# A change to a kernel

A Trainium2 kernel in Tile. Each change is traced through the code before it is run; then its result is given, and at the end why.

## The inputs

From the reference program:

~~~python
D_MODEL = 1024
BATCH = 1
SEQ = 1024
DEPTH = 1
DEC_BATCH = 1
DEC_SEQ = 64
PAST_LEN = 128
CHUNK = 64
EPS = 1e-6
ROPE_THETA = 10000.0
N_HEADS_A = 8
N_KV_A = 2
GROUP_A = N_HEADS_A // N_KV_A
HD_A = 64
D_ATT_A = N_HEADS_A * HD_A
D_KV_A = N_KV_A * HD_A
N_IDX_HEADS = 8
D_IDX = 32
D_QIDX = N_IDX_HEADS * D_IDX
IDX_SCALE = (N_IDX_HEADS * D_IDX) ** -0.5
TOPK_MAX = 256
Q_BLOCK = 128
POOL_WINDOWS = (2, 4, 8, 16)
N_POOL_GROUPS = 4
POOL_GROUP = 128
D_POOL = N_POOL_GROUPS * POOL_GROUP
POOL_HIST = 15
N_MEM = 256
N_HEADS_M = 4
HD_M = 128
D_MEM_ATT = N_HEADS_M * HD_M
N_BRANCH = 3
D_FF = -(-(8 * D_MODEL) // (3 * 256)) * 256
IN_WIDTHS = (D_ATT_A, D_KV_A, D_KV_A, D_QIDX, D_IDX, N_IDX_HEADS, D_POOL, D_MEM_ATT, N_BRANCH * D_MODEL)
D_IN = D_ATT_A + 2 * D_KV_A + D_QIDX + D_IDX + N_IDX_HEADS + D_POOL + D_MEM_ATT + N_BRANCH * D_MODEL
kernel_name = 'hybrid_dsa_pool_memory_streaming_step'
_drawn_inputs = setup_inputs
def setup_inputs(seed: int = 0) -> dict:
    key = jax.random.key(seed)
    ks = jax.random.split(key, 32)
    f32 = jnp.float32
    L = DEPTH
    def nrm(k, shape, scale):
        return jax.random.normal(k, shape, f32) * scale
    def gain(k, shape):
        return 1.0 + 0.1 * jax.random.normal(k, shape, f32)
    return {
        'x_prompt': nrm(ks[0], (BATCH, SEQ, D_MODEL), 1.0),
        'x_sample': nrm(ks[1], (DEC_BATCH, DEC_SEQ, D_MODEL), 1.0),
        'mem_prompt': nrm(ks[2], (BATCH, N_MEM, D_MODEL), 1.0),
        'cache_a_k': nrm(ks[3], (L, DEC_BATCH, PAST_LEN, N_KV_A, HD_A), 1.0),
        'cache_a_v': nrm(ks[4], (L, DEC_BATCH, PAST_LEN, N_KV_A, HD_A), 1.0),
        'cache_idx_k': nrm(ks[5], (L, DEC_BATCH, PAST_LEN, D_IDX), 1.0),
        'cache_pool': nrm(ks[6], (L, DEC_BATCH, POOL_HIST, D_POOL), 1.0),
        'cache_mem_k': nrm(ks[7], (L, DEC_BATCH, N_MEM, N_HEADS_M, HD_M), 1.0),
        'cache_mem_v': nrm(ks[8], (L, DEC_BATCH, N_MEM, N_HEADS_M, HD_M), 1.0),
        'g_mix': gain(ks[9], (L, D_MODEL)),
        'w_in': nrm(ks[10], (L, D_MODEL, D_IN), D_MODEL ** -0.5),
        'g_qa': gain(ks[11], (L, HD_A)),
        'g_ka': gain(ks[12], (L, HD_A)),
        'g_kidx': gain(ks[13], (L, D_IDX)),
        'g_qm': gain(ks[14], (L, HD_M)),
        'g_mem': gain(ks[15], (L, D_MODEL)),
        'w_mem_kv': nrm(ks[16], (L, D_MODEL, 2 * D_MEM_ATT), D_MODEL ** -0.5),
        'g_km': gain(ks[17], (L, HD_M)),
        'w_pool': nrm(ks[18], (L, N_POOL_GROUPS, POOL_GROUP, POOL_GROUP), POOL_GROUP ** -0.5),
        's_pool': gain(ks[19], (L, D_POOL)),
        'w_oa': nrm(ks[20], (L, D_ATT_A, D_MODEL), D_ATT_A ** -0.5),
        'w_ob': nrm(ks[21], (L, D_POOL, D_MODEL), D_POOL ** -0.5),
        'w_om': nrm(ks[22], (L, D_MEM_ATT, D_MODEL), D_MEM_ATT ** -0.5),
        'w_out': nrm(ks[23], (L, D_MODEL, D_MODEL), D_MODEL ** -0.5),
        'g_ffn': gain(ks[24], (L, D_MODEL)),
        'w_gate': nrm(ks[25], (L, D_MODEL, D_FF), D_MODEL ** -0.5),
        'w_up': nrm(ks[26], (L, D_MODEL, D_FF), D_MODEL ** -0.5),
        'w_down': nrm(ks[27], (L, D_FF, D_MODEL), D_FF ** -0.5),
    }
def setup_inputs(seed=0):
    import zlib
    import numpy as np
    out = dict(_drawn_inputs(seed))
    spreads = {}
    factors = {'g_qa': 4.926, 'g_qm': 8.0}
    for name, (base, spread) in spreads.items():
        noise = np.random.default_rng([zlib.crc32(name.encode()), seed]).standard_normal(out[name].shape)
        drawn = base * np.exp(spread * noise) if base else spread * noise
        out[name] = jnp.asarray(drawn.astype(out[name].dtype))
    for name, factor in factors.items():
        out[name] = (out[name] * factor).astype(out[name].dtype)
    return out
~~~

## The kernel

This version passes the check below. Parts that the changes do not touch are left out, as marked.

~~~python
from contextlib import ExitStack, nullcontext
import concourse.bass as bass
import concourse.tile as tile
from concourse import mybir
from concourse._compat import with_exitstack
from concourse.masks import make_identity
F32 = mybir.dt.float32
F32R = mybir.dt.float32r
AF = mybir.ActivationFunctionType
OP = mybir.AluOpType
AX = mybir.AxisListType
PSUM = bass.MemoryType.PSUM
DRAM = bass.MemoryType.DRAM
D = 1024
KT = D // 128
# ... lines 16 to 18 left out
T = SEQ + DEC
NB = 9
TS = [(b * 128, min(128, T - b * 128)) for b in range(NB)]
CH = [(0, 364), (364, 362), (726, 362)]
FCH = [(0, 256), (256, 256), (512, 256), (768, 320)]
OCH = [(0, 384), (384, 384), (768, 320)]
SETS = [(0, 512), (512, 576)]
ACH = [(0, 384), (384, 352), (736, 352)]
# ... lines 27 to 42 left out
def encoder_step(ctx: ExitStack, tc: tile.TileContext, a: dict, o: list):
    nc = tc.nc
    V, A, G, PE, SP = nc.vector, nc.scalar, nc.gpsimd, nc.tensor, nc.sync
    const = ctx.enter_context(tc.tile_pool(name="const", bufs=1))
    wp = ctx.enter_context(tc.tile_pool(name="wp", bufs=1))
    wl = ctx.enter_context(tc.tile_pool(name="wl", bufs=1))
    dram = ctx.enter_context(tc.tile_pool(name="dram", bufs=1, space=DRAM))
# ... lines 50 to 62 left out
        SP.dma_start(dst, bass.AP(tensor=src.tensor, offset=src.offset + off, ap=[[0, 128], [1, n]]))
# ... lines 64 to 73 left out
        return V.tensor_tensor(lo, src, hi.bitcast(F32), op=OP.subtract)
# ... lines 75 to 82 left out
    def split_tiles():
        return [wl.tile([128, 1024], F32R, name=nm, tag=nm, bufs=2) for nm in ("whi", "wlo")]
    def wblock(src, shape, raw=None, hl_=None):
        n = 1
        for s in shape:
            n *= s
        letters = "abc"[:len(shape)]
        pat = f"p ({' '.join(letters)}) -> p {' '.join(letters)}"
        kw = {l: s for l, s in zip(letters, shape)}
        raw = (raw_tile() if raw is None else raw)[:, :n]
        hi, lo = [t[:, :n] for t in (hl_ or split_tiles())]
        if src is not None:
            SP.dma_start(raw.rearrange(pat, **kw), src)
        round_hi(hi, raw)
        lo_of(lo, raw, hi)
        return hi.rearrange(pat, **kw), lo.rearrange(pat, **kw)
    def matmul3(ps, pairs, low_last=False):
        prods = [[(lh, rh), (lh, rl), (ll, rh)] for lh, ll, rh, rl in pairs]
        if low_last:
            prods = [[q for p in prods for q in p[:2]], [p[2] for p in prods]]
        prods = [q for p in prods for q in p]
        for i, (l, r) in enumerate(prods):
            PE.matmul(ps, l, r, start=i == 0, stop=i == len(prods) - 1)
    def rstd(r, ss, inv):
        G.tensor_scalar(r, ss, inv, EPS, op0=OP.mult, op1=OP.add)
        return G.tensor_tensor(r, r, mhalf[:r.shape[0], :r.shape[1]], op=OP.pow)
    def transpose_split(src, n, hi, lo):
# ... lines 110 to 116 left out
        return h_.ins, l_.ins, t_.ins
# ... lines 118 to 125 left out
    def rope(pool, out, src, n, heads, hd, C, S):
# ... lines 127 to 133 left out
        V.tensor_tensor(out, t1, t2, op=OP.add)
    def token_major(w, b, n_out):
        t0, n = TS[b]
        ps = mm()[:n, :n_out]
        matmul3(ps, [(hh[:, k, t0:t0 + n], hl[:, k, t0:t0 + n], w[0][:, k], w[1][k]) for k in range(KT)])
        return ps
    def tm_weights(pool, src, n, given=None):
# ... lines 141 to 146 left out
        for k0 in range(0, KT, step):
            k1 = min(KT, k0 + step)
            raw = wp.tile([128, 1024], F32, name="raw", tag="raw", bufs=3)[:, :(k1 - k0) * n]
            raw = raw.rearrange("p (k j) -> p k j", j=n)
            SP.dma_start(raw, src[:, k0:k1])
            round_hi(hi[:, k0:k1], raw)
            if given:
                lo_of(lo[k0 // step], raw, hi[:, k0:k1])
            else:
                lo_of(lo_all[:, k0:k1], raw, hi[:, k0:k1])
# ... lines 157 to 160 left out
        c = chunks_of(n)
        return ps.rearrange("p (c x) -> p c x", x=512)[:, :len(c), :c[0][1]]
    def as_view(t, n):
        return t.rearrange("p (c x) -> p c x", x=chunks_of(n)[0][1])
    side_m = dram.tile([KT, 2, 128, T], F32, name="side_m")
    side_a = dram.tile([KT, 2, 128, T], F32, name="side_a")
    gate_b = dram.tile([KT, 128, T], F32, name="gate_b")
    q_a = dram.tile([T, 512], F32, name="q_a")
    q_m = dram.tile([T, 512], F32, name="q_m")
    k_t = dram.tile([128, 2, 2, SEQ + PAST + DEC], F32, name="k_t")
# ... lines 171 to 177 stand in the diff
        return wp.tile([128, 1024], F32, name="raw", tag="raw", bufs=3)
    def head_norm(pool, ps, n, heads, hd, out):
        junk = pool.tile([128, 128], F32, name="hjunk", tag="hjunk", bufs=1)
        ss = pool.tile([128, heads], F32, name="hss", tag="hss", bufs=2)
        for h in range(heads):
            A.activation(junk[:n, :hd], ps[:, h * hd:(h + 1) * hd], AF.Square, accum_out=ss[:n, h:h + 1])
        r = pool.tile([128, heads], F32, name="hr", tag="hr", bufs=2)
        rstd(r[:n], ss[:n], 1.0 / hd)
        pv = ps.rearrange("p (h d) -> p h d", h=heads)
        V.tensor_tensor(out, pv, r[:n, :, None].to_broadcast([n, heads, hd]), op=OP.mult)
    def gate_block(w, xh_, xl_, ps, low_last=False):
# ... lines 189 to 197 left out
    def fraw():
        return fil.tile([128, 1024], F32, name="fraw", tag="fraw", bufs=1)
    def fgate(f):
        return wblock(a["w_gates"][f], (KT, 128), fraw())
    def fps(cn):
        return psum[0].tile([128, 512], F32, name="fl", tag="fl", bufs=n_fl[0])[:, :cn]
    def fsig(w, c0, cn, low_last=False):
        ps = fps(cn)
        gate_block(w, hh[:, :, c0:c0 + cn], hl[:, :, c0:c0 + cn], ps, low_last)
        sg = fil.tile([128, 384], F32, name="fsg", tag="fsg", bufs=FSG + FPT)[:, :cn]
        A.activation(sg, ps, AF.Tanh, scale=0.5)
# ... lines 209 to 212 left out
    with tc.tile_pool(name="xphase", bufs=1) as xp:
# ... lines 214 to 220 left out
        SP.dma_start(grow, bass.AP(tensor=a["g_mix"].tensor, offset=a["g_mix"].offset, ap=[[D, 1], [1, D]]))
        one_row = xp.tile([1, 128], F32, name="one_row")
        V.memset(one_row, 1.0)
        for c in (0, 512):
            ps = mm()
            gm_mm = PE.matmul(ps, one_row, grow[:, c:c + 512], start=True, stop=True).ins
            V.tensor_copy(gmix[:, c:c + 512], ps)
        with tc.issue_after(gm_mm):
            for _ in range(4):
                PE.matmul(spin, ident_r, wide_r, start=True, stop=True)
        for b in range(NB):
            t0, n = TS[b]
            xt = raw_tile() if b in (3, 4) else xp.tile([128, D], F32, name="xt", tag="xt", bufs=3)
            ldx.append(SP.dma_start(xt[:n], xrows(b)).ins)
            if b == 2:
                raws = [fraw(), raw_tile()]
                for f, raw in zip((8, 9), raws):
                    SP.dma_start(raw.rearrange("p (k j) -> p k j", k=KT), a["w_gates"][f])
                first.extend(split_tiles() for _ in raws)
                with tc.issue_after(sc_):
                    for (hi, lo), raw in zip(first, raws):
                        G.tensor_scalar(hi, raw, 1.0, 1.0, op0=OP.mult, op1=OP.mult)
            junk = xp.tile([128, D], F16, name="xjunk", tag="xjunk", bufs=1)
            ss = xp.tile([128, 1], F32, name="ss", tag="ss", bufs=3)
            with tc.issue_after(his[b - 2] if b < 5 else his[b - 3]) if b > 2 else nullcontext():
# ... lines 246 to 248 left out
            with tc.issue_after(wlo8) if b == 3 else tc.issue_after(lows[5 if b == 8 else b // 2 * 2 - 1]) if b > 1 else nullcontext():
                sc_ = V.scalar_tensor_tensor(xt[:n], xt[:n], r[:n], gmix[:n], op0=OP.mult, op1=OP.mult).ins
            if b in (2, 3):
                with tc.issue_after(sc_):
                    (hi, lo), raw = first[b - 2], raws[b - 2]
                    wlo8 = lo_of(lo, raw, hi).ins
            for l, k in zip((his, lows, trs), transpose_split(xt, n, hh[:, :, t0:t0 + n], hl[:, :, t0:t0 + n])):
                l.append(k)
            if b == 0:
                for _ in range(3):
                    PE.matmul(spin, ident_r, hh[:, 0:4, t0:t0 + n], start=True, stop=True)
    first[:] = [[t.rearrange("p (k j) -> p k j", k=KT) for t in w] for w in first]
    with tc.issue_after(ldx[-1]):
# ... lines 262 to 264 left out
    V.tensor_scalar(spool_c, spool_c, 0.5, None, op0=OP.mult)
    if True:
# ... lines 267 to 269 left out
        for k in (ldx[4], lows[7]):
            idx_c.enter_context(tc.issue_after(k))
# ... lines 272 to 287 left out
        with tc.issue_after(ldx[4]):
            SP.dma_start(ck, a["cache_idx_k"])
        ck_c = ExitStack()
        for k in (his[5], lows[5]):
            ck_c.enter_context(tc.issue_after(k))
# ... lines 293 to 328 left out
        def idx_scores(b, qt, wv):
# ... lines 330 to 332 left out
            for h in range(HI):
# ... lines 334 to 336 left out
                    PE.matmul(ps[:n, :cn], qt[:, h, :n], kstack[:, k0 + c:k0 + c + cn], start=True, stop=True)
                    A.activation(rl[:n, c:c + cn], ps[:n, :cn], AF.Relu)
                if h == 0:
                    V.tensor_scalar(score[b][:n], rl[:n, :nk], wv[:n, 0:1], None, op0=OP.mult)
                else:
                    s_ = V.scalar_tensor_tensor(score[b][:n], rl[:n, :nk], wv[:n, h:h + 1], score[b][:n],
                                                op0=OP.mult, op1=OP.add).ins
            return s_
        def prepare(i):
            raw = prep.tile([128, 1024], F32, name="praw", tag="praw", bufs=2)
# ... lines 347 to 353 stand in the diff
                SP.dma_start(w_pre[i, j], t.bitcast(F32))
# ... lines 355 to 360 stand in the diff
            if 0 <= b - 1 < NB:
                tq[b - 1] = idx_trans(b - 1, *pj[b - 1])
# ... lines 363 to 370 stand in the diff
        gmem = mp.tile([128, D], F32, name="gmem")
        bcast_row(gmem, a["g_mem"], 0, D)
        gkm = mp.tile([128, 128], F32, name="gkm")
        bcast_row(gkm, a["g_km"], 0, 128)
        mh = mp.tile([128, KT, 256], F32R, name="mh")
        ml = mp.tile([128, KT, 256], F32R, name="ml")
        for i in range(2):
            xt = raw_tile()
            SP.dma_start(xt, a["mem_prompt"][i * 128:(i + 1) * 128])
            h = row_norm(mp, xt, 128, gmem)
            transpose_split(h, 128, mh[:, :, i * 128:(i + 1) * 128], ml[:, :, i * 128:(i + 1) * 128])
        for c in range(4):
            w = tm_weights(mp, a["w_mem_kv"][c], 256)
            for i in range(2):
                ts = slice(i * 128, (i + 1) * 128)
                ps = mm()[:, :256]
                matmul3(ps, [(mh[:, k, ts], ml[:, k, ts], w[0][:, k], w[1][k]) for k in range(KT)])
# ... lines 388 to 390 left out
                if c < 2:
                    head_norm(mp, ps, 128, 2, 128, kv)
                    V.tensor_tensor(kv, kv, gkm[:, None, :].to_broadcast([128, 2, 128]), op=OP.mult)
                    SP.dma_start(o[6][ts, cs], kf)
                    SP.dma_start(mem_k[ts, cs], kf)
                else:
                    A.copy(kf, ps)
                    SP.dma_start(o[7][ts, cs], kf)
                    SP.dma_start(mem_v[ts, cs], kf)
    bp_c = tc.tile_pool(name="bmix", bufs=1)
    bp = bp_c.__enter__()
    bh = bp.tile([128, 4, T], F32R, name="bh")
    bl = bp.tile([128, 4, T], F32R, name="bl")
    if True:
# ... lines 405 to 413 left out
        if True:
# ... lines 415 to 430 left out
            def pooled(g, ph, pl):
                for c0, cn in CH:
                    c1 = c0 + cn
                    ps = mm()[:, :cn]
                    matmul3(ps, [(pwh[:, g], pwl[:, g], ph[:, c0:c1], pl[:, c0:c1])])
                    A.activation(bh[:, g, c0:c1], ps, AF.Copy, scale=spool_c[:, g:g + 1])
                    V.scalar_tensor_tensor(bl[:, g, c0:c1], ps, spool_c[:, g:g + 1], bh[:, g, c0:c1].bitcast(F32),
                                           op0=OP.mult, op1=OP.subtract)
            wait = []
            for g, win in enumerate(WINDOWS):
                wh, wlo = wblock(a["w_ub"][g], (KT, 128), None, ub_tiles())
# ... lines 442 to 444 left out
                for c0, cn in CH:
# ... lines 446 to 451 left out
                if wait:
                    pooled(*wait.pop())
# ... lines 454 to 461 left out
                while step < win:
                    nxt = pp.tile([128, E_], F32, name="pw", tag="pw", bufs=2)
                    for d0 in range(0, E_, PIECE):
                        e0, e1 = max(d0, 2 * step - 1), min(d0 + PIECE, E_)
                        G.tensor_tensor(nxt[:, e0:e1], cur[:, e0:e1], cur[:, e0 - step:e1 - step], op=OP.add)
# ... lines 467 to 476 left out
                wait.append((g, ph, pl))
    with tc.tile_pool(name="qm", bufs=1) as tp:
        for half in range(2):
            given = (pp.tile([128, KT, 256], F32R, name="qmhi", tag="ub", bufs=1),
                     [pp.tile([128, E_], F32R, name="qmlo", tag="pw", bufs=2)[:, :1024].rearrange("p (k j) -> p k j", j=256)
                      for _ in range(2)])
            w = tm_weights(tp, a["w_qm"][half], 256, given)
            for b in range(NB):
                if half == 0 and b == 4:
                    pooled(*wait.pop())
# ... lines 487 to 493 left out
    with tc.tile_pool(name="qa", bufs=1) as qp:
# ... lines 495 to 548 left out
            vf = kr[:n, 2:].rearrange("p h d -> p (h d)")
            SP.dma_start(o[2][t0:t0 + n] if b < 8 else o[8], kf)
            SP.dma_start(o[3][t0:t0 + n] if b < 8 else o[9], vf)
            SP.dma_start(v_a[t0:t0 + n], vf)
            kd = key_split(kr[:n, :2], n)
            if last:
                keys_t(*last)
            last = (kd, n, t0 if b < 8 else SEQ + PAST)
        keys_t(*last)
    def fill_gate(base, dst, f0=0, f1=KT):
        for f in range(f0, f1):
# ... lines 560 to 570 stand in the diff
                ps = fps(cn)
# ... lines 572 to 596 stand in the diff
    for c0, cn in FCH:
        xh_, xl_ = hh[:, :, c0:c0 + cn], hl[:, :, c0:c0 + cn]
        pss = [fps(cn) for _ in first]
        for j, (s, x_) in enumerate(((0, xh_), (0, xl_), (1, xh_))):
            with tc.issue_after(trs[c0 // 128 + 3]) if j == 2 and c0 < 768 else nullcontext():
                for w, ps in zip(first, pss):
                    for k in range(KT):
                        PE.matmul(ps, w[s][:, k], x_[:, k], start=j == 0 and k == 0, stop=j == 2 and k == KT - 1)
        for f, ps in enumerate(pss):
# ... lines 606 to 611 stand in the diff
    MS = 128 ** -0.5
    if True:
        moh, mol = bh, bl
        gp_c = tc.tile_pool(name="gp", bufs=1)
        gp = gp_c.__enter__()
        with tc.tile_pool(name="matw", bufs=1) as mp:
            def mem_softmax(ps, n):
                pv = ps[:n].rearrange("p (h m) -> p h m", h=2)
                mx = mp.tile([128, 2], F32, name="mx", tag="mx", bufs=3)[:n]
                V.tensor_reduce(mx, pv, axis=AX.X, op=OP.max)
# ... lines 622 to 653 left out
            for half in range(2):
# ... lines 655 to 678 left out
                def values_of(t, ex, pp_):
# ... lines 680 to 696 left out
                    ts = slice((t - 1) * 128, (t + 1) * 128)
                    A.copy(moh[:, hs2, ts], pv)
                    lo_of(mol[:, hs2, ts], pv, moh[:, hs2, ts])
                def sample(t):
# ... lines 701 to 705 left out
                    if t == 2:
# ... lines 707 to 709 left out
                        sm_.append(qs)
                    if t == 4:
# ... lines 712 to 715 left out
                        sm_.append(mem_softmax(lg, 64))
                    if t == 6:
# ... lines 718 to 720 left out
                        sm_.append(pT)
# ... lines 722 to 739 left out
    rest = [(f, ci) for f in range(KT) for ci in (1, 0)]
    fill_gate(0, side_a[:, 0], 0, 8)
    for _ in range(1):
        fill_om(*rest.pop(0))
    kv_c = tc.tile_pool(name="kvp", bufs=1)
    kT = kv_c.__enter__().tile([128, 2, 2, SEQ + PAST + DEC], F32R, name="kT")
    def load_keys(c0, c1):
        SP.dma_start(kT[:, :, :, c0:c1].bitcast(F32), k_t[:, :, :, c0:c1])
# ... lines 748 to 759 left out
        ps = mm(F32R)
# ... lines 761 to 766 left out
    def select(tag, tiles, on_act):
        ns = len(tiles)
        def small(name, dt=F32):
            return hpool.tile([128, ns], dt, name=f"{name}_{tag}")
# ... lines 771 to 775 left out
        cols = [(j, b, TS[b][1], nkey[b], 256 if b < 8 else 48) for j, b in enumerate(tiles)]
# ... lines 777 to 787 left out
        def count(bias, scale=None):
            for j, b, n, nk, k in cols:
                sc = score[b][:n]
                bj = 0.0 if bias is None else bias[:n, j:j + 1]
                sj = ssum[:n, j:j + 1]
                if on_act:
                    A.activation(junk[:n, :nk], sc, AF.Sign, bias=bj,
                                 scale=1.0 if scale is None else scale[:n, j:j + 1], accum_out=sj)
                else:
                    V.tensor_scalar(junk[:n, :nk], sc, bj, None, op0=OP.is_ge, op1=OP.add, accum_out=sj)
# ... lines 798 to 800 left out
        V.tensor_tensor(sgn, ssum, cut0, op=OP.is_ge)
        V.tensor_scalar(sgn, sgn, 2.0, -1.0, op0=OP.mult, op1=OP.add)
        V.tensor_tensor(cuta, sgn, cuta, op=OP.mult)
        V.tensor_tensor(cuta, cuta, cutb, op=OP.add)
# ... lines 805 to 812 left out
        if on_act:
# ... lines 814 to 816 left out
            V.tensor_scalar(cand, cand, 1, None, op0=OP.add)
# ... lines 818 to 820 left out
            V.tensor_tensor(shi, shi, hit, op=OP.add)
            V.scalar_tensor_tensor(cand, shi, 16, cand, op0=OP.logical_shift_left, op1=OP.bitwise_or)
            for j, b, n, nk, k in cols:
                V.tensor_scalar(snk[:, j:j + 1], cuta[:, j:j + 1], 0.5, (1 + nk) / 2.0, op0=OP.mult, op1=OP.add)
                signed(b, n, j)
                V.tensor_scalar(junk[:n, :nk], score[b][:n], cand[:n, j:j + 1].bitcast(F32), None,
                                op0=OP.is_ge, op1=OP.add, accum_out=ssum[:n, j:j + 1])
# ... lines 828 to 830 left out
        V.tensor_tensor(thr, tbit.bitcast(F32), sgn, op=OP.mult)
        V.memset(rank, 0.0)
        for j, b, n, nk, k in cols:
# ... lines 834 to 839 left out
            V.tensor_tensor(s, s, above, op=OP.add)
        for bit in range(10, -1, -1):
            if on_act:
                V.tensor_scalar(step, rank, -1.0, 0.5 - 2.0 ** bit, op0=OP.mult, op1=OP.add)
            else:
                V.tensor_scalar(step, rank, 2.0 ** bit, None, op0=OP.add)
            count(step)
            V.tensor_tensor(got, ssum, cut0, op=OP.is_ge)
            V.scalar_tensor_tensor(rank, got, 2.0 ** bit, rank, op0=OP.mult, op1=OP.add)
# ... lines 849 to 862 left out
    aoh, aol = bh, bl
    ORDER = (0, 2, 1, 3)
    HELD = (0, 1, 2, 6, 7, 8)
    a_held = []
    with tc.tile_pool(name="att", bufs=1, side="right") as ap_:
        def wide(name):
            return ap_.tile([128, 1024], F32, name=name, tag="pr", bufs=11)
        vf = [wide("vf").rearrange("p (b c) -> p b c", c=128) for _ in range(2)]
# ... lines 871 to 879 left out
        def queries_t(b):
# ... lines 881 to 885 left out
            if b == BLOCKS[1]:
                with tc.issue_after(ld.ins):
                    load_keys(384, 768)
                    load_keys(768, SEQ + PAST + DEC)
            qs = ap_.tile([128, HA, 2, HDA], F32R, name="qs", tag="qs", bufs=1)
            split_queries(qs, q, n, G)
            ps = tr(F32R)
            for h in range(HA):
                PE.transpose(ps[:, h * 128:h * 128 + n], qs[:n, h].rearrange("p s d -> p (s d)"), ident_r[:n, :n])
            qT = ap_.tile([128, HA, 128], F32R, name="qT", tag="qT", bufs=2)
            A.copy(qT[:, :, :n], ps.rearrange("p (h t) -> p h t", h=HA)[:, :, :n])
            return qT
        def softmax(b, kv, qT):
# ... lines 899 to 904 stand in the diff
                    if nk > 512:
                        lg = tr()
                    elif g in (0, 1):
                        lp = tr()
                        lg = lp[:, :512]
                    else:
                        lg = lp[:, 512:]
                    for i, (c, cn) in enumerate(chunks_of(nk)):
                        for s in range(2):
# ... lines 914 to 919 stand in the diff
                        share = 2 if nk > 256 else 4
                        if len(probs) % share == 0:
                            packed = wide("pr").rearrange("p (h t) -> p h t", h=share)
                        pr = packed[:n, len(probs) % share, :nk]
                    mx = ap_.tile([128, 1], F32, name="mx", tag="mx", bufs=4)[:n]
                    V.tensor_tensor_reduce(as_view(pr, nk), bank_view(lg, nk)[:n], as_view(score[b][:n], nk),
                                           scale=1.0, scalar=3.4e38, op0=OP.add, op1=OP.min, accum_out=mx)
                    A.activation(pr, pr, AF.Exp, bias=mx, scale=-1.0, accum_out=sm[:, len(probs):len(probs) + 1])
                    probs.append(pr)
                V.reciprocal(sm, sm)
                for j, pr in enumerate(probs):
                    G.tensor_scalar(pr, pr, sm[:, j:j + 1], 0.5, op0=OP.mult, op1=OP.mult)
                return probs
        def values(b, kv, probs):
# ... lines 934 to 936 left out
            if True:
                acc = psum[0].tile([128, 512], F32, name="acc", tag="acc", bufs=1)[:, :4 * n]
                nj = len(blocks)
                steps.clear()
                for ji, (c, cn, vi) in enumerate(blocks):
                    pt = mm() if rest or ji % 3 != 2 else fps(512)
                    for i in range(4):
                        t_ = PE.transpose(pt[:cn, i * n:(i + 1) * n], probs[i][:, c:c + cn], ident[:n, :n])
                    steps.append(t_.ins)
# ... lines 946 to 950 left out
                    for i, r in enumerate((ph, pl)):
                        m_ = PE.matmul(acc, vv, r, start=ji == 0 and i == 0, stop=ji == nj - 1 and i == 1)
                    steps.append(m_.ins)
# ... lines 954 to 958 left out
                av = held_of(b, cs) if b in HELD else ot
                V.tensor_tensor(av[0:64], acc[0:64, 0], ot[0:64], op=OP.add)
                V.tensor_tensor(av[64:128], acc[64:128, 1], ot[64:128], op=OP.add)
                if b not in HELD:
                    halves_of(av, cs, t0, n, V if b == BLOCKS[-1] else G)
        def held_of(b, cs):
            h0 = 128 * HELD.index(b)
            return a_held[0][:, cs, h0:h0 + TS[b][1]]
        def halves_of(av, cs, t0, n, eng):
            A.copy(aoh[:, cs, t0:t0 + n], av)
            eng.tensor_tensor(aol[:, cs, t0:t0 + n], av, aoh[:, cs, t0:t0 + n].bitcast(F32), op=OP.subtract)
# ... lines 970 to 979 stand in the diff
                probs = softmax(b, kv, qT)
                if not todo:
                    split_values()
                elif not a_held:
# ... lines 984 to 996 stand in the diff
    def merge(f, c0, cn, gt, pin, ps, after=None):
        c1 = c0 + cn
        if f % 2 == 0 and (f, c0) in FIRST:
            oa_w[f // 2] = prepared(4 + f // 2)
        ow = oa_w[f // 2]
        with tc.issue_after(after) if after else nullcontext():
            matmul3(ps, [(ow[0][:, f % 2, k], ow[1][:, f % 2, k], aoh[:, k, c0:c1], aol[:, k, c0:c1]) for k in range(4)])
        V.scalar_tensor_tensor(gt, gt, 1.0, ps, op0=OP.add, op1=OP.mult)
        V.tensor_tensor(pin, pin, gt, op=OP.add)
    oa_w, early_pin = {}, []
    FIRST = [(f, 0) for f in range(0, KT, 2)]
    for f in range(4):
        gt, pin = merge_bufs(side_a, f, 0, ACH[0][1])
        merge(f, *ACH[0], gt, pin, tr()[:, :ACH[0][1]], (None, last_lm[0], steps[2], steps[-1])[f])
        early_pin.append(pin)
# ... lines 1012 to 1020 left out
    y_d = dram.tile([KT, 128, T], F32, name="y_d")
    mix_c, mixed = [], []
    for i in (1, 0):
# ... lines 1024 to 1027 left out
        mix_c.append(tc.tile_pool(name=f"mix{i}", bufs=1, side="right"))
# ... lines 1029 to 1038 left out
    def keep_mixed(f, c0, cn, pin):
        for i, (t0, n) in enumerate(SETS):
            b0, b1 = max(c0, t0), min(c0 + cn, t0 + n)
            if b0 < b1:
                part, d = pin[:, b0 - c0:b1 - c0], slice(b0 - t0, b1 - t0)
# ... lines 1044 to 1046 left out
    for f in range(KT):
        sides = row.tile([128, 2, T - W1], F32, name="side", tag="side", bufs=3)
        ld = SP.dma_start(sides, side_a[f, :, :, W1:].rearrange("s p t -> p s t")).ins
        if f < len(early_pin):
            keep_mixed(f, *ACH[0], early_pin[f])
        else:
            gt, pin = merge_bufs(side_a, f, *ACH[0])
            merge(f, *ACH[0], gt, pin, mm()[:, :W1])
            keep_mixed(f, *ACH[0], pin)
        for c0, cn in ACH[1:]:
            gt, pin = sides[:, 0, c0 - W1:c0 - W1 + cn], sides[:, 1, c0 - W1:c0 - W1 + cn]
            merge(f, c0, cn, gt, pin, mm()[:, :cn])
            keep_mixed(f, c0, cn, pin)
        if f >= 4:
            with tc.issue_after(ld):
# ... lines 1062 to 1071 left out
    wlo_d = dram.tile([KT, 128, 1024], F32, name="wlo_d")
    w_ld = []
    def out_weights(i, f):
        raw = raw_tile()
        hi, lo = split_tiles()
        w_ld[:] = [SP.dma_start(raw.rearrange("p (k j) -> p k j", k=KT), a["w_out"][f]).ins]
        if i == 0:
            round_hi(hi, raw)
            lo_of(lo, raw, hi)
            SP.dma_start(wlo_d[f], lo.bitcast(F32))
        else:
            SP.dma_start(lo.bitcast(F32), wlo_d[f])
            round_hi(hi, raw)
        return [t.rearrange("p (k j) -> p k j", k=KT) for t in (hi, lo)]
    def out_proj(i, between={}):
# ... lines 1087 to 1090 left out
        for f in range(KT):
            wo = ahead.pop()
            if f + 1 < KT:
                ahead.append(out_weights(i, f + 1))
            if i == 0:
                with tc.issue_after(ld), tc.issue_after(w_ld[0]):
# ... lines 1097 to 1099 left out
            for c0, cn in ([(t0, n)] if n <= 512 else halves(i)):
                c1, d0, d1 = c0 + cn, c0 - t0, c0 - t0 + cn
                ps = mm()[:, :cn]
                gate_block(wo, mixed[i][0][:, :, d0:d1], mixed[i][1][:, :, d0:d1], ps)
                V.tensor_tensor(y[:, f, d0:d1], ps, y[:, f, d0:d1], op=OP.add)
                SP.dma_start(y_d[f, :, c0:c1], y[:, f, d0:d1])
                if f == 0:
                    A.activation(sq[:, d0:d1], y[:, f, d0:d1], AF.Square)
                else:
                    s2 = y0p.tile([128, 576], F32, name="s2", tag="s2", bufs=1)[:, d0:d1]
                    A.activation(s2, y[:, f, d0:d1], AF.Square)
                    G.tensor_tensor(sq[:, d0:d1], sq[:, d0:d1], s2, op=OP.add)
        return sq
    def norm_stat(i, sq):
# ... lines 1114 to 1116 left out
        for j, s in enumerate(starts):
            PE.matmul(pc[:, j:j + 1], sq[:, s:s + 128], ones[:, :1], start=True, stop=True)
        r = yp.tile([128, 5], F32, name="rn", tag="rn", bufs=2)[:, :len(starts)]
        V.tensor_scalar(r, pc[:, :len(starts)], 1.0 / D, EPS, op0=OP.mult, op1=OP.add)
        G.tensor_tensor(r, r, mhalf[:, :len(starts)], op=OP.pow)
        dgs = [yp.tile([128, 128], F32, name="dg", tag="dg", bufs=5) for s in starts]
        for j, dg in enumerate(dgs):
            V.tensor_scalar(dg, ident, r[:, j:j + 1], None, op0=OP.mult)
        return dgs, starts
    def norm_rows(i, dgs, starts):
        n = SETS[i][1]
        rb = yp.tile([128, 576], F32, name="rb", tag="rb", bufs=1)
        for c0 in range(0, n, 512):
# ... lines 1130 to 1135 left out
            c1 = min(c0 + 512, n)
            A.copy(rb[:, c0:c1], ps[:, :c1 - c0])
# ... lines 1138 to 1160 left out
    def pair_product(name, p, sets, outs, finish, loaded=None):
        raws = []
        for e in range(2):
            raw = raw_tile() if name == "w_up" else fa.tile([128, 1024], F32, name="fr", tag="fr", bufs=2)
            ld = SP.dma_start(raw.rearrange("p (k j) -> p k j", k=KT), a[name][p + e * NP])
            raws.append(raw)
        if loaded:
            loaded(ld.ins)
# ... lines 1169 to 1174 left out
        def product(dst, w, q, start, stop, then):
            if turn2[0] % 2 == 0:
                pair_w[:] = split_tiles()
# ... lines 1178 to 1198 left out
        def add(t, ps):
            return lambda i: V.tensor_tensor(t[i], ps[i], t[i], op=OP.add)
        product(chain, a11, 0, True, False, lambda i: A.copy(t11[i], chain[i]))
        s1 = wsum(V if len(sets) > 1 else G, a21, OP.add, a22)
# ... lines 1203 to 1206 left out
        product(side, s4, 2, False, True, add(t12, side))
        s3 = wsum(G, a11, OP.subtract, a21)
        product(chain, s3, 6, False, False, add(t22, chain))
        product(one, a12, 1, True, True, add(t11, one))
        product(chain, a22, 3, False, True, lambda i: finish(i, t21[i], chain[i]))
    def keep_u(i, p, u, t):
        c0, c1 = UC[i], UC[i + 1]
# ... lines 1214 to 1216 left out
        def store():
            SP.dma_start(u_d[p][0, :, c0:c1], b11)
            SP.dma_start(u_d[p][1:3, :, c0:c1].rearrange("q p t -> p q t"), u[:, 1])
            SP.dma_start(u_d[p][3:7, :, c0:c1].rearrange("q p t -> p q t"), t)
        return store
    def down_load(p):
        pool, tag, n = ((dn, "ud", T), (b12_p, "b12", 1024))[p % 2 == 0]
        rs = [pool.tile([128, n], F32, name="dr", tag=tag, bufs=2)[:, :1024] for e in range(2)]
        for e, r in enumerate(rs):
            SP.dma_start(r.rearrange("p (f j) -> p f j", f=KT), a["w_down"][2 * p + e])
        return rs
    def down_sums(r0, r1):
        a11, a21, a12, a22 = r0[:, :512], r0[:, 512:], r1[:, :512], r1[:, 512:]
        V.tensor_tensor(a11, a11, a21, op=OP.subtract)
        V.tensor_tensor(a21, a21, a22, op=OP.add)
        V.tensor_tensor(a22, a22, a11, op=OP.subtract)
        V.tensor_tensor(a12, a12, a22, op=OP.subtract)
    def down_store(p, rs):
        for e, r in enumerate(rs):
            SP.dma_start(s_d[p][e], r)
    def direct(p, between={}):
        n = SETS[0][1]
        h = n // 2
        blocks = [[(HH[0][0][q], HH[0][1][q]) if q is not None else b12_hl for q in qs] for qs in ((0, 1), (None, 2))]
        g = fu.tile([128, 2, n], F32, name="tg", tag="tg", bufs=2)
        for name in ("w_gate", "w_up"):
            for e in range(2):
                w = ahead.pop()
                if nxt:
                    ahead.append(wblock(nxt.pop(0), (KT, 128)))
# ... lines 1247 to 1259 left out
    def hidden(p, sets):
# ... lines 1261 to 1269 left out
        def sums_loads(ins):
            with tc.issue_after(ins):
                got.extend((s, down_load(s)) for s in SUMS_AT.get(p, ()))
        def stores(ins):
            for f in later:
                f()
            if p == NP - 1:
                sums_loads(ins)
        pair_product("w_gate", p, sets, g, gate_last, stores)
        later.clear()
# ... lines 1280 to 1284 left out
        sums_of.clear()
        v = {i: out(i, "tu", 1) for i in sets}
        def up_last(i, t, ps):
# ... lines 1288 to 1291 left out
            later.append(keep_u(i, p, gi, vi.rearrange("p e c t -> p (e c) t")))
        pair_product("w_up", p, sets, v, up_last, sums_loads if p < NP - 1 else None)
        if p < NP - 1:
            for s, rs in got:
                down_sums(*rs)
            sums_of.extend(got)
# ... lines 1298 to 1305 left out
    UC = (0, SETS[0][1] // 2, T // 2)
    u_d = [dram.tile([7, 128, T // 2], F32, name=f"u{p}") for p in range(NP)]
    s_d = [dram.tile([2, 128, 1024], F32, name=f"s{p}") for p in range(NP)]
# ... lines 1309 to 1317 left out
    def first_sums(k, rb):
        sums = [fa.tile([128, 512], F32, name="ws", tag="ws", bufs=4) for _ in range(2)]
        block_sums(0, k, rb, HH[0], [t[:, e * 256:e * 256 + 256] for t in sums for e in range(2)], b12_hl)
    def first_rows():
        rb0.append(norm_rows(0, *st.pop()))
        first_sums(0, *rb0)
    st, rb0 = [], []
    sq1 = out_proj(1, {1: lambda: st.append(norm_stat(0, sq0)), 2: first_rows, 3: lambda: first_sums(1, *rb0),
                       4: lambda: first_sums(2, *rb0), 5: lambda: first_sums(3, *rb0)})
    st.append(norm_stat(1, sq1))
# ... lines 1328 to 1330 left out
    HH.append(combos(hp1_c.__enter__(), 1))
# ... lines 1332 to 1337 left out
    ahead = [wblock(nxt.pop(0), (KT, 128))]
    rbs = []
    direct(0, {("w_gate", 1): lambda: rbs.append(norm_rows(1, *st.pop())),
# ... lines 1341 to 1353 left out
    def down_block(q, p):
        early = late is None
        if early:
            raw, uf = raw_tile()[:, :512], fa.tile([128, 1024], F32, name="fr", tag="fr", bufs=2)[:, :T // 2]
            wh, wlo = [t[:, :512] for t in split_tiles()]
            ud = dn.tile([128, T], F32R, name="ud", tag="ud", bufs=2)
            uh, ul = ud[:, :T // 2], ud[:, T // 2:]
        else:
            raw = late.tile([128, 512], F32, name="raw2", tag="raw2", bufs=8)
# ... lines 1363 to 1365 left out
        last_ld[:] = [SP.dma_start(uf, u_d[p][q]).ins]
        if q in (0, 1, 3):
            f0 = 4 if q == 3 else 0
            SP.dma_start(raw.rearrange("p (f j) -> p f j", f=4), a["w_down"][2 * p + (q > 0)][:, f0:f0 + 4])
        else:
            e, h = {6: (0, 0), 4: (0, 1), 2: (1, 0), 5: (1, 1)}[q]
            SP.dma_start(raw, s_d[p][e, :, h * 512:h * 512 + 512])
        A.copy(wh, raw)
        lo_of(wlo, raw, wh)
# ... lines 1375 to 1377 left out
    def down_mm(acc, ops, f, i, start, stop):
        wh, wlo, uh, ul = ops
        fs, cs = slice(f * 128, f * 128 + 128), slice(UC[i], UC[i + 1])
        for j, (l, r) in enumerate(((wh, uh), (wh, ul), (wlo, uh))):
# ... lines 1382 to 1385 left out
    for q, first_, last_, fh, c, done in ((4, True, False, 1, 1, False), (2, False, True, 0, 1, False), (1, True, True, 0, 0, False),
# ... lines 1387 to 1390 left out
        def evict(f, i):
            s0 = SETS[i][0] + c * (SETS[i][1] // 2)
            y = yl[:, 4 * fh + f, s0:s0 + SETS[i][1] // 2]
            V.tensor_tensor(y, acc[f, i], y, op=OP.add)
# ... lines 1395 to 1398 left out
        for p in range(NP):
# ... lines 1400 to 1407 left out
            if q == 4 and p == 5:
                with tc.issue_after(last_ld[0]):
                    for f in later:
                        f()
            if q in Y_AT:
                for f, i in FI[max(0, 2 * p - 12 if q == 4 and p < 9 else p - 3):max(0, 2 * p - 10 if q == 4 and p < 9 else p - 2)]:
                    f, c0 = f + 4 * Y_AT[q][0], SETS[i][0] + Y_AT[q][1] * (SETS[i][1] // 2)
                    with tc.issue_after(last_ld[0]):
# ... lines 1416 to 1419 left out
            else:
                held.append(ops)
        for f, i in FI:
            for j, ops in enumerate(held):
# ... lines 1424 to 1427 left out
_OUTS = [(1, 1024, 1024), (1, 64, 1024), (1, 1, 1024, 2, 64), (1, 1, 1024, 2, 64), (1, 1, 1024, 32), (1, 1, 15, 512),
# ... lines 1429 to 1437 left out
def kernel(**inputs):
# ... lines 1439 to 1447 left out
    for g, win in enumerate(WINDOWS):
# ... lines 1449 to 1452 left out
    arr = {
# ... lines 1454 to 1462 left out
        "w_oa": cols(x["w_oa"][0], 128), "w_ob": cols(x["w_ob"][0], 128), "w_om": cols(x["w_om"][0], 128),
# ... lines 1464 to 1479 left out
    outs = [nc.dram_tensor(f"out_{i}_dram", s, F32, kind="ExternalOutput").ap() if s else None for i, s in enumerate(_FLAT)]
# ... lines 1481 to 1484 left out
    rest = tuple(np.asarray(r.results[0][f"out_{i}_dram"]).reshape(s) for i, s in enumerate(_OUTS) if i > 1)
    return (y_all[:SEQ].reshape(_OUTS[0]), y_all[SEQ:].reshape(_OUTS[1])) + rest
~~~

## The check

Each version is built for the chip and then run in the instruction-level simulator with its race detector on. The run must end, and the outputs must be finite and agree with the reference within bounds. A version can fail by a data race, a semaphore race, a deadlock, NaN or inf, wrong values, a read of memory that it has not written, or a refusal by the build. The simulator fills memory that was never written with NaN and refuses most reads of bytes that still belong to an earlier tile. Tile gives a tile its slot at its first write; tiles of one tag take their slots in the order in which the code first writes them, while other ready work may be reordered; a deadlock over slots is found when the kernel is built.

## Change 1, to the kernel above

~~~diff
--- before.py
+++ after.py
@@ -171,7 +171,8 @@
     v_a = dram.tile([T, 128], F32, name="v_a")
     mem_k = dram.tile([256, 512], F32, name="mem_k")
     mem_v = dram.tile([256, 512], F32, name="mem_v")
-    w_pre = dram.tile([KT, 2, 128, 1024], F32, name="w_pre")
+    w_pre = dram.tile([12, 2, 128, 1024], F32, name="w_pre")
+    ob_x = dram.tile([128, 8, OCH[2][1]], F32, name="ob_x")
     def xrows(b):
         return a["x_prompt"][b * 128:(b + 1) * 128] if b < 8 else a["x_sample"]
     def raw_tile():
@@ -347,7 +348,7 @@
             hi, lo = [prep.tile([128, 1024], F32R, name=nm, tag=nm, bufs=1) for nm in ("phi", "plo")]
             f = i % 4 * 2
             SP.dma_start(raw.rearrange("p (f k j) -> p f k j", f=2, k=4),
-                         a["w_om" if i < 4 else "w_oa"][f:f + 2].rearrange("f p k j -> p f k j"))
+                         a[("w_om", "w_oa", "w_ob")[i // 4]][f:f + 2].rearrange("f p k j -> p f k j"))
             G.tensor_scalar(hi, raw, 1.0, 1.0, op0=OP.mult, op1=OP.mult)
             lo_of(lo, raw, hi)
             for j, t in enumerate((hi, lo)):
@@ -355,6 +356,7 @@
         prep_c = tc.tile_pool(name="prep", bufs=1)
         prep = prep_c.__enter__()
         pj, tq = {}, {}
+        to_split = [8, 9, 10, 11, 0, 1, 2, 3, 4, 5, 6, 7]
         for b in range(NB + 3):
             if b < NB:
                 pj[b] = idx_proj(b)
@@ -363,8 +365,8 @@
             if 0 <= b - 2 < NB and tq[b - 2]:
                 last_sc = idx_scores(b - 2, *tq[b - 2])
                 with tc.issue_after(last_sc):
-                    for i in ((b - 4,) if b < 10 else (6, 7)):
-                        prepare(i)
+                    for _ in range(1 if b < 6 else 2):
+                        prepare(to_split.pop(0))
         prep_c.__exit__(None, None, None)
     ip_c.__exit__(None, None, None)
     with tc.tile_pool(name="mem", bufs=1) as mp:
@@ -560,11 +562,16 @@
             w = fgate(base + f)
             for c0, cn in CH:
                 SP.dma_start(dst[f, :, c0:c0 + cn], fsig(w, c0, cn))
+    def prepared(i):
+        ts = split_tiles()
+        for j, t in enumerate(ts):
+            SP.dma_start(t.bitcast(F32), w_pre[i, j])
+        return [t.rearrange("p (f k j) -> p f k j", f=2, k=4) for t in ts]
     def fill_ob():
         for f in range(KT):
             if f % 2 == 0:
-                ow = wblock(a["w_ob"][f:f + 2].rearrange("f p k j -> p f k j"), (2, 4, 128), fraw())
-            for c0, cn in CH:
+                ow = prepared(8 + f // 2)
+            for c0, cn in OCH[:2]:
                 c1 = c0 + cn
                 pt = fil.tile([128, 384], F32, name="fpt", tag="fsg", bufs=FSG + FPT)[:, :cn]
                 SP.dma_start(pt, gate_b[f, :, c0:c1])
@@ -572,25 +579,41 @@
                 matmul3(ps, [(ow[0][:, f % 2, k], ow[1][:, f % 2, k], bh[:, k, c0:c1], bl[:, k, c0:c1]) for k in range(4)])
                 V.scalar_tensor_tensor(pt, pt, 1.0, ps, op0=OP.add, op1=OP.mult)
                 SP.dma_start(side_m[f, 1, :, c0:c1], pt)
-    def prepared(i):
-        ts = split_tiles()
-        for j, t in enumerate(ts):
-            SP.dma_start(t.bitcast(F32), w_pre[i, j])
-        return [t.rearrange("p (f k j) -> p f k j", f=2, k=4) for t in ts]
     om_w = {}
     def merge_bufs(src, f, c0, c1):
         t = gp.tile([128, 2, 384], F32, name="gt", tag="gt", bufs=4)[:, :, :c1 - c0]
         SP.dma_start(t, src[f, :, :, c0:c1].rearrange("s p t -> p s t"))
         return t[:, 0], t[:, 1]
-    def fill_om(f, ci, other=False):
+    ob_t, late_m = [], {}
+    def ob_late(f, after):
+        c0, cn = OCH[2]
+        if not ob_t:
+            ob_t.extend(wp.tile([128, 1024], F32R, name="obx", tag="raw", bufs=3) for _ in range(3))
+            for i, t in enumerate(ob_t):
+                n = min(3, 8 - 3 * i)
+                SP.dma_start(t[:, :n * cn].rearrange("p (s t) -> p s t", s=n).bitcast(F32), ob_x[:, 3 * i:3 * i + n])
+        if f % 2 == 0:
+            om_w["b"] = prepared(8 + f // 2)
+        t = gp.tile([128, 2, 384], F32, name="gt", tag="gt", bufs=4)[:, :, :cn]
+        SP.dma_start(t[:, 0], side_m[f, 0, :, c0:c0 + cn])
+        SP.dma_start(t[:, 1], gate_b[f, :, c0:c0 + cn])
+        late_m[f] = t
+        x = [ob_t[j // 3][:, j % 3 * cn:j % 3 * cn + cn] for j in range(8)]
+        with tc.issue_after(after):
+            ps = fps(cn)
+            matmul3(ps, [(om_w["b"][0][:, f % 2, k], om_w["b"][1][:, f % 2, k], x[k], x[4 + k]) for k in range(4)])
+        V.scalar_tensor_tensor(t[:, 1], t[:, 1], 1.0, ps, op0=OP.add, op1=OP.mult)
+    def fill_om(f, ci, other=False, after=None):
         if (f // 2, ci == 2) not in om_w:
             om_w[f // 2, ci == 2] = prepared(f // 2)
         ow = om_w[f // 2, ci == 2]
         c0, cn = OCH[ci]
         c1 = c0 + cn
-        gt, pin = merge_bufs(side_m, f, c0, c1)
+        t = late_m.get(f)
+        gt, pin = merge_bufs(side_m, f, c0, c1) if t is None else (t[:, 0], t[:, 1])
         ps = mm()[:, :cn] if other else fps(cn)
-        matmul3(ps, [(ow[0][:, f % 2, k], ow[1][:, f % 2, k], bh[:, k, c0:c1], bl[:, k, c0:c1]) for k in range(4)])
+        with tc.issue_after(after) if after else nullcontext():
+            matmul3(ps, [(ow[0][:, f % 2, k], ow[1][:, f % 2, k], bh[:, k, c0:c1], bl[:, k, c0:c1]) for k in range(4)])
         V.scalar_tensor_tensor(gt, gt, 1.0, ps, op0=OP.add, op1=OP.mult)
         G.tensor_tensor(pin, pin, gt, op=OP.add)
         SP.dma_start(side_a[f, 1, :, c0:c1], pin)
@@ -606,6 +629,8 @@
             sg = fil.tile([128, 384], F32, name="fsg", tag="fsg", bufs=FSG + FPT)[:, :cn]
             A.activation(sg, ps, AF.Tanh, scale=0.5)
             SP.dma_start(gate_b[f, :, c0:c0 + cn], sg)
+    for j, t in enumerate((bh, bl)):
+        SP.dma_start(ob_x[:, 4 * j:4 * j + 4], t[:, :, OCH[2][0]:].bitcast(F32))
     fill_gate(8, gate_b, 2, 8)
     fill_gate(16, side_m[:, 0], 0, 8)
     fill_ob()
@@ -899,6 +924,7 @@
             n, nk, k0 = TS[b][1], nkey[b], 0 if b < 8 else SEQ
             if True:
                 probs = []
+                logits.clear()
                 sm = ap_.tile([128, 4], F32, name="sm", tag="sm", bufs=4)[:n]
                 for g in ORDER:
                     h = kv * 4 + g
@@ -914,6 +940,7 @@
                             lm = PE.matmul(lg[:n, i * 512:i * 512 + cn], qT[:, h, :n], kT[:, kv, s, k0 + c:k0 + c + cn],
                                            start=s == 0, stop=s == 1)
                     last_lm[:] = [lm.ins]
+                    logits.append(lm.ins)
                     if nk > 512:
                         pr = wide("pr")[:n, :nk]
                     else:
@@ -970,10 +997,16 @@
         def release(bs):
             for b in bs:
                 halves_of(held_of(b, slice(0, 4)), slice(0, 4), *TS[b], G)
-        todo, steps, last_lm = None, [], []
+        todo, steps, last_lm, logits = None, [], [], []
         for i in range(3):
             fill_om(*rest.pop(0), other=i % 3 > 0)
-        late_fills = [2, 2, 1, 1, 1, 1]
+        late_fills = [3, 3, 3, 3, 2, 2]
+        def fill(after):
+            e = rest.pop(0)
+            if len(e) > 1:
+                fill_om(*e, after=after)
+            else:
+                ob_late(*e, after)
         for b in BLOCKS:
             qT = queries_t(b)
             for kv in range(2):
@@ -984,13 +1017,16 @@
                     early_c.__exit__(None, None, None)
                     held_c = tc.tile_pool(name="held", bufs=1)
                     a_held.append(held_c.__enter__().tile([128, 4, 128 * len(HELD) - 64], F32, name="a_held"))
-                for _ in range(1 if b in HELD else late_fills.pop(0)):
-                    fill_om(*rest.pop(0))
+                if b in HELD:
+                    fill(None)
                 if todo:
                     values(*todo)
+                if b not in HELD:
+                    for i in range(late_fills.pop(0)):
+                        fill(logits[i])
                 if not rest and b in HELD:
                     release(HELD[:3])
-                    rest = [(f, 2) for f in range(KT)]
+                    rest = [e for f in range(0, KT, 2) for e in ((f,), (f + 1,), (f, 2), (f + 1, 2))]
                 todo = (b, kv, probs)
         values(*todo)
         release(HELD[3:])
~~~

### Trace

**Step 1. Inventory.**
- `w_pre` grows from 8 to 12 DRAM entries. `ob_x` [128, 8, 320] is new in DRAM.
- `prepare(i)` picks w_om, w_oa or w_ob by `i // 4`.
- `to_split` reorders the splits, with one or two per trip.
- `fill_ob` takes weights from `prepared(8 + f // 2)` and covers only `OCH[:2]`. `prepared` moves up.
- `ob_late` is new. It uses three tiles of tag "raw", tag "gt", tags "whi"/"wlo" and PSUM tag "fl".
- `fill_om` can take gate and addend from `late_m` and gains `after`.
- `bh` and `bl` columns from 768 are stored to `ob_x`.
- `logits` collects four matmuls per softmax.
- `late_fills`, `fill`, the order around `values`, and the late `rest` list change.

**Step 2. Are all twelve entries written?** The old body ran `(b-4,) if b < 10 else (6, 7)`, and entries 0 to 7 were all consumed by a passing kernel, so the guarded trips are b = 4 to 10. A trip at b = 11 fails `b - 2 < NB`. The new counts are b=4: 8; b=5: 9; b=6: 10, 11; b=7: 0, 1; b=8: 2, 3; b=9: 4, 5; b=10: 6, 7. That is 1+1+5·2 = 12, so `to_split.pop(0)` never meets an empty list. For i = 11, `f = i % 4 * 2` is 6 and the source is w_ob[6:8]. For i = 4 it is w_oa[0:2].

**Step 3. Can two splits in a trip block each other?** `phi` and `plo` have bufs=1. The second G write waits for the first `phi` tile's store and for the first `lo_of`. Those depend on nothing later. The enclosing `issue_after(last_sc)` points at an instruction already traced. The chain only runs forward.

**Step 4. Weight layout in `fill_ob`.** The old block used `(2, 4, 128)`. `prepare` fills `"p (f k j)"` with f=2, k=4, leaving j=128, and `prepared` returns the same view. `ow[0][:, f % 2, k]` therefore names the same weights. The hi half now comes from G multiplying by 1.0 into F32R, the method already used for entries 0 to 7. The tiles have bufs=2: 8, 9, 10 and 11 alternate, and each earlier pair's last reader precedes the request that reuses it. The `first` pairs end in the FCH loop, and `fill_gate` pairs end before `fill_ob`.

**Step 5. Widths in `fill_ob`.** The chunks are (0, 384) and (384, 384). `pt` is 384 wide and `fps` is 512 wide, one bank in fp32. The result covers `side_m[f, 1]` columns 0 to 768. Columns 768 to 1088 are no longer written, which raises the question of who reads them.

**Step 6. Readers of the missing columns.** The printed reader is `merge_bufs(side_m, f, c0, c1)` in `fill_om`. With ci 0 or 1 it stops at 768. With ci = 2 it would read unwritten data unless `late_m` has f. The late list for f=0 gives `(0,), (1,), (0,2), (1,2)`, and for f=6 gives `(6,), (7,), (6,2), (7,2)`. Each one-element entry runs `ob_late`, which sets `late_m[f] = t` before the pair. Every ci=2 call takes the tile. The ci 0 and 1 calls are finished before the first late entry, so none receives a wrong 320-column tile.

**Step 7. The saved operand.** `ob_x[:, 4 * j:4 * j + 4]` receives `t[:, :, 768:]`, 4 by 320 columns, from `bh` then `bl`. All four groups are complete: the last `pooled(*wait.pop())` is in the qm phase. The stores are traced before the memory attention writes `moh, mol = bh, bl`. Tile tracks that write-after-read, and the DRAM tile's later load is tracked as well. A DMA completion wait is what the Trainium skill requires between two such DMAs, and Tile supplies it.

**Step 8. Reading it back.** The three tiles take n = min(3, 8-3i) = 3, 3, 2 slices, 960, 960 and 640 columns, all within 1024. Slice j is at `ob_t[j // 3]`, offset `j % 3 * 320`: j=0 at tile 0 offset 0, j=4 at tile 1 offset 320, j=7 at tile 2 offset 320. `x[k]` is hi and `x[4 + k]` is lo, as `matmul3` expects. The F32R bits pass through an F32 view, as with `kT`.

**Step 9. Arithmetic.** `t[:, 1]` starts as the ob gate tanh and becomes (1 + tanh)·ps, the value once stored in `side_m[f, 1]`. `t[:, 0]` is the om gate from `side_m[f, 0]`, filled over all columns by `fill_gate(16, side_m[:, 0], 0, 8)`. `fill_om` then adds both and stores `side_a`. V has one PSUM input, and G touches only SBUF tiles.

**Step 10. Counts in the attention loop.** `rest` has 16 entries, less 1, less 3, leaving 12. Six HELD blocks by two kv consume 12, so the list empties on the last HELD trip. The new late list has 16 entries, and `late_fills` sums to 3·4+2·2 = 16 over blocks 3, 4, 5 by two kv. BLOCKS is left out, but the old counts (12, then 8 over six trips) fit HELD first. `fill` sees the rebound `rest` through its closure.

**Step 11. The new ordering edges.** `softmax` clears `logits` and appends four; `fill(logits[i])` uses i at most 2. Those matmuls are traced before the fill, so no edge points forward. In the last late trip `values` now sees a nonempty `rest` and takes `mm()` instead of `fps(512)`. That is a legal buffer, and the fill's "fl" request is older than the final `values`.

**Step 12. Slot rotation, late phase.** Weights go 8, 0, 9, 1, 10, 2, 11, 3. Pair 9 needs pair 8's slot, last read in `ob_late(1)`, already earlier. Pair 1 needs pair 0's slot, last read in `fill_om(1, 2)`. The "gt" tag holds two live tiles, then two more at `ob_late(2)` and `(3)`, against bufs=4. The early merges come after these.

**Step 13. The "raw" tag.** The `obx` tiles hold all 3 slots from `ob_late(0)` to `ob_late(7)`. Any `raw_tile()` first written between them in a chain that `ob_late(7)` needs would deadlock. The printed attention code allocates from `ap_`, `gp`, `mm` and `fps`, among others, and nothing of tag "raw" besides `obx`. The lines that load `q` in `queries_t` are left out, so its tag is not visible. Blocks 4 and 3 load queries within the span, which makes this an open place. Later users such as `out_weights` come after the last reader.

**Step 14. Columns of `bh`.** The late `fill_om` reads columns from 768, while blocks 3 to 5 write `aoh` at 384 to 768. Blocks 6 to 8 are released after the loop. `values` moving ahead of the fills overwrites nothing that they read.

**Step 15. Weighing.** No printed line gives a fault. The riskiest new access is the ci=2 merge, whose old source is no longer written. `late_m[f] = t`, with the order of the `rest` list, closes it. A residual risk is a deadlock over "raw" through the unseen query load. The forecast is that the version passes.

Verdict before the run: it passes the check (chance of passing: 79 in 100).

### Result

The version passed the check. It also gave the right result on a Trainium2 chip.

## Why change 1 passed

A near version produced NaN or inf:

~~~text
NonfiniteError: w_pre_89 has 131072 nan elements, 100%
~~~

From that version to this one:

~~~diff
--- before.py
+++ after.py
@@ -357,4 +357,5 @@
         prep = prep_c.__enter__()
         pj, tq = {}, {}
+        to_split = [8, 9, 10, 11, 0, 1, 2, 3, 4, 5, 6, 7]
         for b in range(NB + 3):
             if b < NB:
@@ -365,6 +366,6 @@
                 last_sc = idx_scores(b - 2, *tq[b - 2])
                 with tc.issue_after(last_sc):
-                    for i in ((b + 4,), (2 * b - 12, 2 * b - 11))[b > 5]:
-                        prepare(i)
+                    for _ in range(1 if b < 6 else 2):
+                        prepare(to_split.pop(0))
         prep_c.__exit__(None, None, None)
     ip_c.__exit__(None, None, None)
~~~

The split schedule is the easiest place to break. `fill_ob` and `ob_late` call `prepared(8 + f // 2)`, so entries 8 to 11 of `w_pre` must be written first, as must 0 to 7 for the om and oa weights. The rule comes from the code: each index read must be among those passed to `prepare`.

`to_split = [8, 9, 10, 11, 0, ..., 7]` lists all twelve once. One pop for `b` 4 and 5 and two for `b` 6 to 10 make 12, so the list empties exactly.

The near version used `((b + 4,), (2 * b - 12, 2 * b - 11))[b > 5]`. That gives 8, 9, then 0,1; 2,3; 4,5; 6,7; and at `b` = 10 it gives 8, 9 again. It also makes 12 calls, but 10 and 11 are never written. The message reports 131072 NaN elements, 100%, which is 128 × 1024, one hi or lo slab. The slab is likely `w_pre[10, 0]`, first read by `fill_ob` at f = 4; the message does not name the index.

The other new risk, `side_m[f, 1]` unwritten from column 768, is closed by `late_m[f] = t`: each `(f,)` entry runs before its `(f, 2)` entry.

The trace in hindsight. The forecast was right. Step 2 decided it, by listing which entries each trip splits: 1 + 1 + 5·2 = 12, every index once. Its trip range is inferred from the old loop, since the lines that set `tq` are partly left out. Step 6 rightly closed the unwritten `side_m` columns. Steps 10, 13 and 14 lean on the unprinted `BLOCKS`, and step 13 on the unprinted query load, whose tag it could not see. The pass settles these doubts: the build found no deadlock over tag "raw", and the fills consumed every entry. Step 15 named the `late_m` read as the riskiest access, while the near version's run broke in the schedule of step 2.

To carry over. When a change extends a table of prepared tiles and reschedules the calls that fill it, list the index of every call and compare that set with every index read; here a matching count of 12 calls still hid two unwritten entries.
